# A change to a kernel

A Trainium2 kernel in raw Bass. Each change is traced through the code before it is run; then its result is given, and at the end why.

## The inputs

From the reference program:

~~~python
D_MODEL = 1024
BATCH = 1
SEQ = 256
DEPTH = 2
CHUNK = 64
EPS = 1e-6
ROPE_BASE = 10000.0
RET_HEADS = 4
RET_DIM = 128
RET_VDIM = 128
ATT_HEADS = 8
ATT_DIM = 64
ATT_LEFT_CHUNKS = 8
REL_CLIP = 128
REL_SIZE = CHUNK - 1 + REL_CLIP + 1
SB_HEADS = 16
SB_DIM = 64
SB_BLOCK = 128
N_EXPERTS = 16
N_GROUPS = 4
TOP_K = 2
D_EXPERT = 512
N_EVEN = (DEPTH + 1) // 2
N_ODD = DEPTH // 2
RET_W = RET_HEADS * RET_DIM
RET_VW = RET_HEADS * RET_VDIM
ATT_W = ATT_HEADS * ATT_DIM
EVEN_IN = 2 * RET_W + 2 * RET_VW + 3 * ATT_W
EVEN_MIX = RET_VW + ATT_W
EVEN_SPLITS = (RET_W, 2 * RET_W, 2 * RET_W + RET_VW, 2 * RET_W + 2 * RET_VW,
               2 * RET_W + 2 * RET_VW + ATT_W, 2 * RET_W + 2 * RET_VW + 2 * ATT_W)
SB_W = SB_HEADS * SB_DIM
ODD_IN = 3 * SB_W
HEAD_DIM = 64
ROPE_DIM = HEAD_DIM // 4
ROPE_THETA = 500000.0
Q_BLOCK = 128
FOX_HEADS = D_MODEL // (2 * HEAD_DIM)
NSA_HEADS = D_MODEL // (2 * HEAD_DIM)
NSA_KV_GROUPS = 2
NSA_HPG = NSA_HEADS // NSA_KV_GROUPS
def setup_inputs(seed=0):
    out = dict(first_inputs(seed))
    for name, value in second_inputs(seed + 1).items():
        if name != "x":
            out[name + "_2"] = value
    return out
def setup_inputs(seed=0):
    import zlib
    import numpy as np
    out = dict(_drawn_inputs(seed))
    spreads = {}
    factors = {'att_q_norm_g': 8.0,
     'att_k_norm_g': 3.837,
     'ev_cmp_pos_k_2': 29.431,
     'ev_cmp_pos_v_2': 4.089,
     'od_lambda_2': 8.0,
     'od_subln_g_2': 64.0,
     'att_rel_bias': 3.241}
    for name, (base, spread) in spreads.items():
        noise = np.random.default_rng([zlib.crc32(name.encode()), seed]).standard_normal(out[name].shape)
        drawn = base * np.exp(spread * noise) if base else spread * noise
        out[name] = __import__('jax').numpy.asarray(drawn.astype(out[name].dtype))
    for name, factor in factors.items():
        out[name] = (out[name] * factor).astype(out[name].dtype)
    return out
~~~

## The kernel

This version passes the check below. Parts that the changes do not touch are left out, as marked.

~~~python
import concourse.bass as bass
from concourse import mybir
from contextlib import ExitStack
import numpy as np
F32 = mybir.dt.float32
F32R = mybir.dt.float32r
I32 = mybir.dt.int32
ALU = mybir.AluOpType
ACT = mybir.ActivationFunctionType
AX = mybir.AxisListType
S, D = 256, 1024
TB = S // 128
KD = D // 128
CHUNK = 64
RET_HEADS, RET_DIM = 4, 128
ATT_HEADS = 8
HD = 64
EXPERTS, GROUPS, PER_GROUP, D_EXP = 16, 4, 4, 512
D_FF = 2816
EVEN_IN, ODD_IN, EV_IN, OD_IN = 3584, 3072, 2848, 3072
MEM_HEADS, MEM_W = 4, 256
CMP_N = 15
SLOTS = 128
RING = 3
TILE = 2048
SPLITS = 3
NEG = -1.0e30
EPS = 1e-6
# ... lines 29 to 35 stand in the diff
EVEN_ORDER = [0, 1, 4, 5, 2, 6, 3]
PASS_TILES = 6 * PER_GROUP
NORMED = {"ev_in": 9, "od_in": 19}
EV_ORDER = [3, 4, 5, 0, 1, 2]
class Count:
    def __init__(self, sem, at=0):
        self.sem, self.at, self.n = sem, at, 0
    def up(self):
        self.n += 1
        return self.sem, 1
    def now(self):
        return self.sem, self.at + self.n
class Plan:
    def __init__(self):
        self.tiles, self.chunks, self.turns, self.splits = [], [], {}, []
        self.pe_tiles = self.halves = 0
        self.evac = {"act": 0, "dve": 0}
        self.loads = [0] * RING
        self.others = {"ada": 0, "mem": 0, "sum": 0}
        self.n_turns = 0
    def tile(self, user="pe", split=True):
        n = len(self.tiles)
        self.loads[n % RING] += 16
        t = dict(n=n, slot=n % RING, loaded=self.loads[n % RING], user=user, size=TILE)
        if user == "pe":
            t["order"] = self.pe_tiles
            self.pe_tiles += 1
            if split:
                t["split"] = len(self.splits)
                self.splits.append(n)
        else:
# ... lines 67 to 91 left out
def make_plan():
    p = Plan()
    st = {"ada": [], "mem": []}
# ... lines 95 to 100 left out
                then()
        st.setdefault(name, []).append((ts, [p.chunk(ts[1], tb == 1, evac) for tb in range(TB)]))
    def proj(name, cols, evac):
        for j in range(-(-cols // 512)):
            group(name, evac, min(512, cols - 512 * j))
    def ada(count):
        for _ in range(count):
            j = len(st["ada"])
            st["ada"].append(p.tiles_of(2, user="sum" if j in SUMMED else "ada"))
            if j + 1 == IN_SPLITS[0]:
                st["ada"] += [None] * len(IN_SPLITS)
                p.others["ada"] += 2 * len(IN_SPLITS)
    def mem():
        st["mem"].append(p.tile(user="mem"))
    def experts(l):
        st[f"moe{l}"] = p.tiles_of(PASSES * PASS_TILES)[0]
    def feed_forward(l):
        st[f"ffn{l}"] = p.tiles_of(3 * FFN_STEPS)[0]
        p.evac["dve"] += 4
    def cross(l):
        t = p.tile()
        st[f"caq{l}"] = (t, [p.chunk(t, i == 1, "act") for i in range(2)])
        t = p.tile()
        st[f"cao{l}"] = (t, [p.chunk(t, i == 3, "dve") for i in range(4)])
    ada(ADA_FIRST)
    for l in range(2):
        p.turn(f"mem{l}", KD)
    p.turn("a0h1", KD)
    for j in range(7):
        group("even_in", "act")
# ... lines 131 to 137 stand in the diff
    experts(0)
    p.turn("a1h1", KD)
    for j in range(6):
        group("odd_in", "act", then=mem if j == 1 else lambda: None)
        ada(1 <= j <= ADA_ODD)
    p.turn("a1qk", 16)
    ada(ADA_A1)
    proj("odd_out", D, "dve")
    (first, low_banks), (second, high_banks) = st["odd_out"]
    for x, y in zip(low_banks, high_banks):
        p.chunks[x], p.chunks[y] = {**p.chunks[y], "q": x}, {**p.chunks[x], "q": y}
    st["odd_out"] = [(first, high_banks), (second, low_banks)]
    p.turn("a1raw", 2)
    experts(1)
    def compress():
        st["cmp"] = p.tiles_of(2, split=False)
    for j in EV_ORDER:
        group("ev_in", "act", min(512, EV_IN - 512 * j), compress if j == EV_ORDER[-1] else lambda: None)
    (_, before_last), last_two = st["ev_in"][-2][0], st["ev_in"][-1][0]
    p.used_in_order([*st["cmp"], before_last, *last_two])
    p.turn("b0sparse", 8)
    p.turn("b0forget", 8)
    proj("ev_out", D, "dve")
    mem()
    cross(0)
    mem()
    feed_forward(0)
    proj("od_in", OD_IN, "act")
    p.turn("b1q", 8)
    p.turn("b1k", 8)
# ... lines 168 to 171 left out
    assert len(st["ada"]) == 24
    return p, st
def build(nc, a, out):
# ... lines 175 to 177 left out
    with ctx:
# ... lines 179 to 234 left out
        before = CS[:, 128:256]
        strict = CS[:, 128:512]
        upto = CS[:, 512:640]
        after = CS[:, 640:768]
# ... lines 239 to 260 left out
        PS = ctx.enter_context(nc.psum_tensor("banks", [128, 8, 512], F32))
# ... lines 262 to 279 left out
        mod_ready = sem("mod_in_psum")
        mod_taken = sem("mod_taken")
# ... lines 282 to 359 left out
        FHH, FHL = PARTS[:, 4096:4608], PARTS[:, 4608:5120]
        END_HIGH, END_LOW = SCRR[:, 0:512], SCRR[:, 512:1024]
        def y_high(y, h):
            if isinstance(y, int) and y == PASSES:
                return OVER_YH[:, 512 * h:512 * (h + 1)]
            return YH[:, bass.ds(y * D + h * 512, 512)]
        def y_low(y, h):
            if isinstance(y, int) and y == PASSES:
                return NH[h][:, 0:512]
            return YL[h][:, bass.ds(y * 512, 512)]
        def scatter_bank(l, c):
            return 4 + (c + 2 * l) % 4
        def slot(n):
            return W[:, n % RING, :]
        def cols(w, lo, n, k0=0, k=KD):
            return w.rearrange("(k p) n -> p k n", p=128)[:, k0:k0 + k, lo:lo + n]
        def high(s):
            return HI[:, s % SPLITS, :]
        def low(s):
            return LO[:, s % SPLITS, :]
        def half_of(ap, i, size=TILE):
            return ap[:, i * size // 2:(i + 1) * size // 2]
        def pair(n, k):
            s = tiles[n]["split"]
            return [ap.rearrange("p (k n) -> p k n", k=k) for ap in (high(s), low(s))]
        HIGH_AHEAD, LOW_AHEAD = {"a0": (), "b0": ()}, {"a0": (), "b0": ()}
        PASS_ORDER = [("g", 0), ("u", 0), ("g", 1), ("u", 1), ("d", 0), ("g", 2), ("u", 2), ("d", 1),
                      ("g", 3), ("u", 3), ("d", 2), ("d", 3)]
        PLACE = {x: i for i, x in enumerate(PASS_ORDER)}
        STICKS = 8
# ... lines 390 to 395 stand in the diff
        def stick_logs_at(t):
            return AUX[:, 768 * (t % 2):768 * (t % 2 + 1)].rearrange("p (e n) -> p e n", e=2)
        def stick_probs_at(t):
            return AUX[:, 1536 + 768 * (t % 2):2304 + 768 * (t % 2)].rearrange("p (e n) -> p e n", e=2)
        W2K, W2V = W2[:, 0:128], W2[:, 128:192]
        TAIL = PR[:, TB * EV_IN:]
        CT, VC, VB = TAIL[:, 0:256], TAIL[:, 256:384], TAIL[:, 384:896]
        KC = TAIL[:, 1182:1246].rearrange("p (g c) -> p g c", g=2)
        KD4 = NB[:, :, 512:1024].rearrange("p t (x n) -> p t x n", x=4)
        XS = [NB[:, i, 0:512].rearrange("p (k n) -> p k n", k=16) for i in range(2)]
        XP = [NB[:, 1, 512 + 128 * i:640 + 128 * i] for i in range(2)]
        CP = NB[:, 0, 512:768].rearrange("p (t n) -> p t n", t=TB)
        PCT = TAIL[:, 926:1182]
        negsel = AUX[:, 0:1024].rearrange("p (h n) -> p h n", h=8)
        GT = ST[:, 264:312].rearrange("p (t n) -> p t n", t=TB)
        DIAG = PR[:, 6144:6400].rearrange("p (t n) -> p t n", t=TB)
        JUNK = [PR[:, 2048 + 512 * i:2560 + 512 * i] for i in range(4)]
        class Pairs:
            def __init__(self, name, P=None):
                self.name, self.wide = name, name[:2] == "ca"
                self.keys = [256, 256] if self.wide else [128, 256]
                self.width = sum(self.keys)
                self.first, self.first_out, count, self.out_banks = {
                    "a0": (0, 0, 4, [2, 3]), "b0": (4, 4, 12, [6, 7]), "ca0": (16, 12, 2, [6, 7]),
                    "ca1": (18, 14, 2, [6, 7])}[name]
                self.first_wide = {"ca0": 0, "ca1": 2}.get(name, 0)
                self.score_sets = 1 if name == "a0" else 2
                self.weight_sets = 2 if self.wide else 3
                self.deep = name != "a0"
                self.lag = 2 if self.deep else 1
# ... lines 426 to 506 left out
        def _(eng):
            def free(n, i):
                if n >= RING:
# ... lines 510 to 516 left out
                    else:
                        eng.wait_ge({"ada": ada_used, "mem": mem_used}[old["user"]], old["order"] + 1)
# ... lines 519 to 528 left out
            def ada(count=1):
                for _ in range(count):
                    j = loaded_chunks[0]
                    loaded_chunks[0] += 1
                    group(st["ada"][j], a["ada_w"][j // 12, j % 12])
# ... lines 534 to 580 left out
                                eng.wait_ge(ovf[l]["used"], n - RING + 1)
                            eng.dma_start(slot(n).rearrange("p (x n) -> p x n", x=2),
                                          whole(expert_source(l, kind, group, e, half)))\
                                .then_inc(ovf_loaded[l][n % RING], 16)
                    eng.wait_ge(ovf[l]["used"], PASS_TILES)
            def feed_forward(l):
                base = st[f"ffn{l}"]
                up, down = [a["ffn_wg_2"][l], a["ffn_wu_2"][l]], a["ffn_wd_2"][l]
                def source(i, s):
                    return up[i][s] if i < 2 else down[s - 1]
                for i in range(2):
                    load(base + i, source(i, 0))
                first_split = tiles[base]["split"]
                if tiles[base - 1]["user"] == "mem":
                    eng.wait_ge(mem_used, tiles[base - 1]["order"] + 1)
                with eng.Fori(0, (FFN_STEPS - 1) // 2) as it:
                    for j in range(6):
                        n = base + 2 + j
                        src = source(j % 3, it * 2 + 1 + j // 3)
                        for x in range(2):
                            eng.wait_ge(split_ready, 2 * (first_split + 2 + j - RING) + x + 1 + it * 12)
                            load_half(n, x, src)
                load(base + 3 * FFN_STEPS - 1, down[FFN_STEPS - 1])
            def cross(l):
                load(st[f"caq{l}"][0], a["ca_wq_2"][l])
                load(st[f"cao{l}"][0], a["ca_wo_2"][l])
            ada(ADA_FIRST)
            for j in range(7):
                group(st["even_in"][j][0], a["even_w_in"][EVEN_ORDER[j]])
                ada(ADA_EVEN.count(j))
            for n in range(len(IN_SPLITS)):
# ... lines 612 to 618 stand in the diff
            for j in range(6):
                if j == 1:
                    load(st["odd_in"][1][0][0], a["odd_w_in"][1, 0])
                    overflow(0)
                    mem()
                    eng.wait_ge(moe["scattered"], 1)
                    load(st["odd_in"][1][0][1], a["odd_w_in"][1, 1])
                else:
                    group(st["odd_in"][j][0], a["odd_w_in"][j])
                ada(1 <= j <= ADA_ODD)
            ada(ADA_A1)
            stream("odd_out", a["odd_w_out"])
            experts(1)
            for j, (ts, _) in enumerate(st["ev_in"]):
                w = a["ev_w_in_last"] if EV_ORDER[j] == EV_IN // 512 else a["ev_w_in_2"][EV_ORDER[j]]
                if j in (1, 5):
                    load(ts[0], w[0])
                    if j == 1:
                        overflow(1)
                    else:
                        for i, name in enumerate(("ev_cmp_w1_k_2", "ev_cmp_w1_v_2")):
                            load(st["cmp"][i], a[name])
                    load(ts[1], w[1])
                else:
                    group(ts, w)
            stream("ev_out", a["ev_w_out_2"])
            mem()
            cross(0)
            mem()
            feed_forward(0)
            stream("od_in", a["od_w_in_2"])
# ... lines 650 to 658 left out
        def _(eng):
# ... lines 660 to 780 left out
            def group(ts, qs, n, fresh, halfway=None, amid=None, by_half=False, done=0):
                for i, t in list(enumerate(ts))[done:]:
                    if i and halfway is not None:
                        halfway()
# ... lines 785 to 805 left out
            def project(name, width=lambda j: 512, between=lambda j: None, fresh=None, halfway=lambda j: None, state=None,
                        amid=lambda j, i: None, by_half=False, begun=False):
                for j, (ts, qs) in enumerate(st[name]):
                    if j == 0 and state is not None:
                        group_of_state(ts, qs, width(j), state)
                    else:
                        group(ts, qs, width(j), None if j else fresh, lambda: halfway(j), lambda i: amid(j, i),
                              by_half and j == 0, int(begun and j == 0))
                    between(j)
            def ada_part(j, i, bank):
# ... lines 816 to 820 left out
                else:
                    t = st["ada"][j][i]
# ... lines 823 to 829 left out
            def ada_parts(j, bank):
                for i in range(2):
                    ada_part(j, i, bank)
            def modulate(j, bank, after=0, at=0):
                acc, bank = ACC[j % 2], B[bank]
                if j in SUMMED:
                    column = ones[:, 0:1]
                    eng.wait_ge(ada_summed, 2 * (tiles[st["ada"][j][1]]["order"] + 1))
                else:
                    column = one_in_32
                    eng.wait_ge(ada_copied, STRIPS.index(j) + 1)
                if after:
                    eng.wait_ge(mod_taken, after)
                if (j % 12) // 2 in (2, 5):
                    mm = eng.matmul(bank[:, :], column.to_broadcast([128, 128]), acc, start=True, stop=True)
                else:
                    for i in range(4):
                        mm = eng.matmul(bank[:, at + i:at + i + 1], acc[:, i * 128:(i + 1) * 128], column,
                                        start=True, stop=True)
                mm.then_inc(mod_ready, 1)
# ... lines 850 to 869 left out
            def attention(pairs, between=lambda t: None, first=lambda t: None, clear=lambda t: None):
# ... lines 871 to 920 left out
                for t in range(n + 2):
# ... lines 922 to 935 left out
                    between(t)
# ... lines 937 to 1064 left out
            def scatter(m, l, high, taken, sources, between=lambda again: None):
# ... lines 1066 to 1081 left out
                between(open_first)
# ... lines 1083 to 1116 left out
            def route(l):
# ... lines 1118 to 1131 left out
                if l == 0:
                    ada_parts(15, 3)
# ... lines 1134 to 1142 left out
            def experts(l):
                route(l)
                base = st[f"moe{l}"]
                if l == 0:
                    modulate(15, 6, at=260)
# ... lines 1148 to 1175 left out
            ada_parts(0, 4)
            eng.wait_ge(consts_loaded, CONSTS)
            turn_normed("mem0")
            ada_parts(1, 5)
            modulate(0, 6)
# ... lines 1181 to 1183 left out
            ada_parts(2, 4)
            modulate(1, 7)
            stay_busy(0, 2)
            ada_part(3, 0, 5)
            modulate(2, 6, 1)
# ... lines 1189 to 1191 left out
            modulate(3, 7, 2)
# ... lines 1193 to 1214 left out
                eng.matmul(b[:, at:at + 128], s_[:, 0:128], v(0), start=True, stop=True)
                eng.matmul(b[:, at + 128:at + 256], s_[:, 128:256], v(0), start=True, stop=False)
                eng.matmul(b[:, at + 128:at + 256], s_[:, 256:384], v(1), start=False, stop=True).then_inc(ret_values, 1)
            def in_even(j):
                if j in (2, 3, 5):
                    c = {2: 4, 3: 5, 5: 6}[j]
                    modulate(c, 2 + c % 2, c - 1)
                if j == 3:
                    eng.wait_ge(heads_rotated, 1)
                    for x in range(4):
                        turn_a0(x, 256 * x)
                if j == 5:
                    eng.wait_ge(a0_normed, 1)
                    for x in range(4):
                        turn_a0(4 + x, 2048 + 256 * x)
                    eng.wait_ge(mod_taken, 7)
                    eng.wait_ge(pieces_taken, 4)
                    for h in range(2):
                        retention_scores(h)
            def within_even(j):
                if j == 6:
                    eng.wait_ge(pieces_taken, 8)
                    for h in range(2, RET_HEADS):
                        retention_scores(h)
            project("even_in", fresh=by_pair, between=in_even, halfway=within_even, by_half=True)
            eng.wait_ge(copied["act"], chunks[st["even_in"][5][1][1]]["done"])
            ada_parts(8, 6)
            for h in range(RET_HEADS):
                retention_values(h)
            modulate(7, 7, 7)
# ... lines 1245 to 1252 stand in the diff
                    eng.wait_ge(a0_mixed, 1)
                    for k in range(RET_HEADS):
                        for tb in range(TB):
                            at = S * (k % 2) + 128 * tb
                            block, by = of_normed(k, tb)
                            mm = eng.transpose(B[2 + k // 2][:, at:at + 128], block, by)
                        if k % 2:
                            mm.then_inc(feature_turned, 2)
            attention(Pairs("a0", P0), in_a0, clear=lambda t: features_wait(2) if t < 2 else None)
            eng.wait_ge(mod_taken, 13)
# ... lines 1263 to 1271 stand in the diff
            experts(0)
            eng.wait_ge(moe["multiplied"], 2)
            mem_steps(16, [half_of(B[5], i, 512) for i in range(2)])
            turn_normed("a1h1", (2, 2, 2, 2))
            def in_odd(j):
                if 2 <= j:
                    modulate(14 + j, 2 + j % 2, 13 + j)
            def within_odd(j):
                if j == 0:
                    eng.wait_ge(mem_taken, 1)
            project("odd_in", fresh=by_pair, between=in_odd, halfway=within_odd)
            eng.wait_ge(mod_taken, 20)
            P1 = pview(ODD_IN)
            eng.wait_ge(copied["act"], chunks[st["odd_in"][-1][1][-1]]["done"])
            stay_busy(0, 4)
            turn("a1qk", lambda i, tb: P1[:, tb, i * 128:(i + 1) * 128])
            turns_taken("a1qk")
            def stick_scores(t):
                b = stick_banks(t)
                for e in range(2):
                    eng.matmul(b[:, e, :], stick_ident, stick_mask, start=True, stop=False, skip_group_check=True)
                for to, keys, asks in ((slice(0, 256), slice(0, 128), slice(0, 256)),
                                       (slice(256, 384), slice(128, 256), slice(128, 256))):
                    for e in range(2):
                        rows = slice(HD * e, HD * (e + 1))
                        mm = eng.matmul(b[:, e, to], QK[rows, 8 + t, keys], QK[rows, t, asks], start=False, stop=False,
                                        skip_group_check=True)
                return mm
            eng.wait_ge(consts_made, STICK_MADE)
            for t in range(STICKS + 2):
                if t < STICKS:
                    if t >= STICK_SETS:
                        eng.wait_ge(stick_probs, t - STICK_SETS + 1)
                    stick_scores(t).then_inc(stick_scored, 1)
                if 1 <= t <= STICKS:
                    stay_busy(4, 9 if t == 1 else 0)
                    eng.wait_ge(stick_logs, t)
                    b, L = stick_banks(t - 1), stick_logs_at(t - 1)
                    for e in range(2):
                        eng.matmul(b[:, e, :], minus_upto, L[:, e, :], start=False, stop=False, skip_group_check=True)
                        mm = eng.matmul(b[:, e, 128:256], minus_ones, L[:, e, 256:384], start=False, stop=True,
                                        skip_group_check=True)
                    mm.then_inc(stick_summed, 1)
                if t >= 2:
                    eng.wait_ge(stick_probs, t - 1)
                    if t >= 3:
                        eng.wait_ge(stick_split, t - 2)
                    A = stick_probs_at(t - 2)
                    for e in range(2):
                        h, rows = 2 * (t - 2) + e, slice(HD * e, HD * (e + 1))
                        v = [P1[:, jb, 2048 + HD * h:2048 + HD * (h + 1)] for jb in range(TB)]
# ... lines 1323 to 1330 stand in the diff
            wh, wl = [ap(tiles[first_tile]["split"]).rearrange("p (k n) -> p k n", k=4) for ap in (high, low)]
            for tb, q in enumerate(first_chunks):
                bank_free(q)
                mm = products(B[4 + q % 4][:, :], [(tokens(k, tb), (wh[:, k, :], wl[:, k, :])) for k in range(4)], stop=False)
            mm.then_inc(*used.up())
            eng.wait_ge(mod_taken, 24)
            eng.wait_ge(stick_split, STICKS)
            project("odd_out", begun=True, halfway=lambda j: turn_first_halves(1) if j else shift_products(1))
            experts(1)
            P2 = pview(EV_IN)
            LF = ST[:, 0:256].rearrange("p (t n) -> p t n", t=TB)
            HC = ST[:, 0:60]
            def sparse_source(i, tb):
                return P2[:, tb, 1544 + i * 128:1672 + i * 128] if i < 4 else KD4[:, tb, i - 4, :]
            def in_ev(j):
                if j == 3:
                    eng.wait_ge(heads_rotated, 2)
                    turn("b0sparse", sparse_source)
                if j == 4:
                    for i in range(2):
                        eng.wait_ge(cmp_dve, 2 + i)
                        mm = eng.matmul(B[2 + i][:, 128:160], XP[i], sum4, start=True, stop=True)
                    mm.then_inc(cmp_pe, 1)
            def amid_ev(j, i):
                if (j, i) == (4, 1):
                    eng.wait_ge(gates_copied, 1)
                    eng.wait_ge(cmp_dve, 1)
                    for i, t in enumerate(st["cmp"]):
                        loaded(t)
                        w1 = slot(t).rearrange("p (k n) -> p k n", k=16)
                        for k in range(16):
# ... lines 1362 to 1383 left out
            project("ev_in", lambda j: min(512, EV_IN - 512 * EV_ORDER[j]), in_ev, None, within_ev, after_experts(1), amid_ev)
# ... lines 1385 to 1416 left out
            project("ev_out")
# ... lines 1418 to 1518 left out
            project("od_in", halfway=within_od, state=fed)
# ... lines 1520 to 1527 left out
            project("od_out", fresh=lambda k: features_wait(), amid=lambda j, i: turn_heads(1) if (j, i) == (0, 0) else None)
# ... lines 1529 to 1531 left out
        def _(eng):
# ... lines 1533 to 1700 left out
            def attention(pairs, ahead=(), between=lambda t: None):
# ... lines 1702 to 1721 left out
                for t in range(n + 1 + pairs.lag):
# ... lines 1723 to 1735 left out
                    between(t)
# ... lines 1737 to 1835 left out
            def experts(l):
# ... lines 1837 to 1844 left out
                if l == 0:
                    copy_ada(15, 3)
# ... lines 1847 to 1871 left out
            def copy_ada(j, bank):
                eng.wait_ge(ada_used, 2 * (STRIPS.index(j) + 1))
                eng.activation(ACC[j % 2], B[bank][:, :], ACT.Copy).then_inc(ada_copied, 1)
# ... lines 1875 to 1906 left out
                at = 512 * EVEN_ORDER[j]
                splits(min(end - 1, tiles[ts[1]]["split"] + 3))
                if j == 4:
                    root(32, HD)
                for tb, q in enumerate(qs):
                    eng.wait_ge(by_name[chunks[q]["ready"][0]], chunks[q]["ready"][1])
                    if j in (2, 3):
                        eng.activation(a0_squares(tb, j), B[4 + q % 4][:, :], ACT.Square).then_inc(a0_squared, 1)
                    eng.activation(P0[:, tb, at:at + 512], B[4 + q % 4][:, :], ACT.Silu if j == 6 else ACT.Copy)\
                        .then_inc(copied["act"], 1)
                if j == 3:
                    for x in range(4):
                        take_a0(x)
                if j == 5:
                    for x in range(4):
                        take_a0(4 + x, AG[:, x // 2:x // 2 + 1])
                    splits(end)
            copy_ada(8, 6)
            for h in range(RET_HEADS):
                eng.wait_ge(ret_values, 2 * (h // 2) + 2)
                for tb in range(TB):
                    at = 256 * (h % 2) + 128 * tb
                    eng.activation(P0[:, tb, 128 * h:128 * (h + 1)], B[2 + h // 2][:, at:at + 128], ACT.Square,
                                   accum_out=VAR[:, 4 * tb + h:4 * tb + h + 1]).then_inc(ret_squared, 1)
            eng.wait_ge(ret_squared, TB * RET_HEADS)
            take_root(VAR, 8, RET_DIM)
            def in_a0(t):
                if t == 1:
                    for i in range(2):
                        features[0] += 2
# ... lines 1937 to 1943 stand in the diff
                if t in (3, 4):
                    split_half()
# ... lines 1946 to 1951 stand in the diff
            splits(tiles[st["moe0"]]["split"] + 1)
            take_first_halves(0)
            norm_and_take_raw(0)
            experts(0)
            norm_x(2)
            eng.wait_ge(scales_ready, 4)
            take_turned("a1h1", feature, lambda i: (SCL[:, 2, i:i + 1], MOD[:, 1, i:i + 1]), True)
            take_mem(0, B[5].rearrange("p (a n) -> p a n", a=2))
            P1 = pview(ODD_IN)
            take_project("odd_in", lambda j, tb: P1[:, tb, j * 512:(j + 1) * 512],
                         tiles[st["odd_in"][-1][0][1]]["split"] + 1)
            take_turned("a1qk", lambda i: QK[:, i, :], lambda i: (HD ** -0.5, None) if i < 8 else None)
            eng.preload_act_table_set("natural_log_exp_and_others")
            for t in range(STICKS + 3):
                if t < STICKS:
                    eng.wait_ge(stick_scored, t + 1)
                    g = stick_logs_at(t)
                    eng.activation(g, stick_banks(t), ACT.Abs).then_inc(*done.up())
                    eng.wait_ge(*done.now())
                    eng.activation(g, g, ACT.Exp, scale=-1.0).then_inc(*done.up())
                    eng.wait_ge(*done.now())
                    eng.activation(g, g, ACT.Ln, bias=1.0).then_inc(stick_log, 1)
                if 1 <= t <= STICKS:
                    eng.wait_ge(stick_summed, t)
                    if t >= 3:
                        eng.wait_ge(stick_valued, t - 2)
                    eng.activation(stick_probs_at(t - 1), stick_banks(t - 1), ACT.Exp).then_inc(stick_probs, 1)
                if 2 <= t < STICKS + 2:
                    eng.wait_ge(stick_valued, t - 1)
                    eng.activation(HH[:, t - 2, :], B[6][:, 0:S], ACT.Copy).then_inc(stick_high, 1)
# ... lines 1982 to 2032 left out
            def cross(l):
# ... lines 2034 to 2042 left out
                attention(Pairs(f"ca{l}"), between=lambda t: warm(ACT.Sqrt) if t == 2 else None)
# ... lines 2044 to 2132 left out
        def _(eng):
# ... lines 2134 to 2214 left out
            def fold_gains(l):
                eng.wait_ge(scales_ready, 3 * l + 2)
                V(RWG, RW[:, :, :], wide(SCL[:, 2 * l + 1, :].unsqueeze(2), 128, KD, EXPERTS), ALU.mult).then_inc(*vec.up())
                eng.tensor_copy(ROUTER_SHIFT, B[2][:, 0:EXPERTS]).then_inc(scales_ready, 1)
# ... lines 2219 to 2228 left out
            def project(name, end=len(plan.splits), between=lambda j: None, before=lambda j: None):
                for j, (ts, _) in enumerate(st[name]):
                    before(j)
                    splits(min(end, tiles[ts[1]]["split"] + 3))
                    between(j)
# ... lines 2234 to 2330 left out
            def low_state(gain, units, between=lambda u: None):
                for u in units:
# ... lines 2333 to 2339 left out
                    between(u)
# ... lines 2341 to 2361 left out
            def attention(pairs, ahead=(), between=lambda t: None, divided=lambda t: None):
# ... lines 2363 to 2388 left out
                for t in range(n + 2 + pairs.lag):
# ... lines 2390 to 2410 left out
                    between(t)
# ... lines 2412 to 2445 left out
            def copy_ada(j, bank):
                eng.wait_ge(ada_used, 2 * (STRIPS.index(j) + 1))
                eng.tensor_copy(ACC[j % 2], B[bank][:, :]).then_inc(ada_copied, 1)
            ada_at = [0]
            def ada_steps(count):
                for _ in range(count):
                    n, k = divmod(ada_at[0], KD)
                    ada_at[0] += 1
                    j = SUMMED[n]
                    acc, t = ACC[j % 2], tiles[st["ada"][j][k // 4]]
                    w = slot(t["n"]).rearrange("p (k n) -> p k n", k=4)[:, k % 4]
                    if k % 2 == 0:
                        eng.wait_ge(w_loaded[t["slot"]][k % 4 // 2], t["loaded"])
                    if k == 0:
                        eng.wait_ge(mod_ready, j - 1)
                        ins = eng.tensor_scalar(acc, w, CF[:, 0:1], None, ALU.mult)
                    else:
                        if k % 2 == 0:
                            eng.wait_ge(ada_summed, 4 * n + k // 2)
                        else:
                            settle()
                        ins = eng.scalar_tensor_tensor(out=acc, in0=w, scalar=CF[:, k:k + 1], in1=acc, op0=ALU.mult,
                                                       op1=ALU.add)
                    ins.then_inc(*(vec.up() if k % 2 == 0 else (ada_summed, 1)))
            ada_taken = [0]
            def ada_take(j, bank, at=0):
                l, i = j // 12, j % 12
                if i == 4:
                    eng.wait_ge(gates_loaded, 16 * (l + 1))
                eng.wait_ge(mod_ready, j + 1)
                bank, to = B[bank], MOD[:, l, 4 * i:4 * i + 4]
                ada_taken[0] += 1
                if i // 2 in (2, 5):
                    g = GB[:, int(i // 2 == 5), (i % 2) * 512:(i % 2 + 1) * 512]
                    V(g, bank[:, :], g, ALU.add).then_inc(mod_taken, 1)
                else:
                    V(to, bank[:, at:at + 4], ABF[:, l, 4 * i:4 * i + 4], ALU.add).then_inc(mod_taken, 1)
                if i in (3, 9):
                    n = 2 * l + i // 6
                    eng.wait_ge(mod_taken, ada_taken[0])
                    at = 8 + 24 * (i // 6)
                    eng.scalar_tensor_tensor(out=SCL[:, n, :], in0=MOD[:, l, at:at + 8], scalar=1.0, in1=GM[:, n, :],
                                             op0=ALU.add, op1=ALU.mult).then_inc(scales_ready, 1)
# ... lines 2489 to 2664 left out
            def experts(l):
# ... lines 2666 to 2668 left out
                if l == 0:
                    ada_take(15, 6, 260)
# ... lines 2671 to 2694 left out
            copy_ada(0, 4)
# ... lines 2696 to 2699 left out
            copy_ada(1, 5)
            ada_take(0, 6)
            take_turned("mem1", lambda i: MEM_HT[1][:, i, :], lambda i: (GM[:, 11, i:i + 1], None))
            eng.wait_ge(turned, turns["mem1"][0] + KD)
            copy_ada(2, 4)
            eng.wait_ge(x_loaded, 16)
            normalise(lambda tb: X[:, tb, :])
            ada_take(1, 7)
            ada_take(2, 6)
            copy_ada(3, 5)
            split_half()
            ada_take(3, 7)
# ... lines 2712 to 2715 left out
            def in_even(j):
                if j in (2, 3, 5):
                    c = {2: 4, 3: 5, 5: 6}[j]
                    ada_take(c, 2 + c % 2)
# ... lines 2720 to 2736 left out
                                                    AX.X, ALU.add)
                    ins.then_inc(var_ready, 1)
                if j == 4:
                    root(32)
                    eng.wait_ge(copied["act"], chunks[st["even_in"][3][1][1]]["done"])
                    for tb in range(TB):
                        q = P0[:, tb, 2048:3072].rearrange("p (h n) -> p h n", h=16)
                        ins = V(q, q, wide(RSD[:, 16 * tb:16 * tb + 16].unsqueeze(2), 128, 16, HD), ALU.mult)
                    ins.then_inc(a0_normed, 1)
            splits(tiles[st["even_in"][0][0][1]]["split"] + 1)
            project("even_in", tiles[st["even_in"][-1][0][1]]["split"], in_even,
                    lambda j: ada_steps(KD) if j in ADA_EVEN else None)
            eng.wait_ge(late_loaded, BIAS)
            for h in range(RET_HEADS):
                if h == 2:
                    splits(tiles[st["even_in"][-1][0][1]]["split"] + 1)
                eng.wait_ge(ret_scores, h + 1)
                V(SCR[:, h, :], B[(2, 3, 0, 1)[h]][:, 0:384], SCR[:, h, :], ALU.mult).then_inc(ret_decayed, 1)
            eng.wait_ge(bias_masked, 1)
            ada_take(7, 7)
            def in_a0(t):
                if t == 0:
                    root(8)
                    eng.wait_ge(copied["act"], chunks[st["even_in"][-1][1][-1]]["done"])
                    for h in range(RET_HEADS):
                        for tb in range(TB):
                            at = 256 * (h % 2) + 128 * tb
                            ins = eng.scalar_tensor_tensor(out=NB[:, tb, 128 * h:128 * (h + 1)], in0=B[2 + h // 2][:, at:at + 128],
                                                           scalar=RSD[:, 4 * tb + h:4 * tb + h + 1],
                                                           in1=P0[:, tb, 1536 + 128 * h:1664 + 128 * h], op0=ALU.mult, op1=ALU.mult)
# ... lines 2767 to 2774 stand in the diff
                        parts[0] += 2
                        eng.wait_ge(features_high, parts[0])
                        hl, hh = [ap[:, 2 * i:2 * i + 2, :].rearrange("p k n -> p (k n)") for ap in (HL, HH)]
                        V(hl, B[2 + i][:, :], hh.bitcast(F32), ALU.subtract).then_inc(features_split, 2)
# ... lines 2779 to 2784 stand in the diff
                          lambda j: None if j else fold_gains(0))
            norm_and_take_raw(0)
            experts(0)
            norm_x()
            take_turned("a1h1", feature, lambda i: (SCL[:, 2, i:i + 1], MOD[:, 1, i:i + 1]), True)
            def in_odd(j):
                if j >= 2:
                    ada_take(14 + j, 2 + j % 2)
            eng.tensor_scalar(minus_upto, before, 1.0, None, ALU.subtract).then_inc(*vec.up())
            eng.tensor_scalar(minus_ones, ones, -1.0, None, ALU.mult).then_inc(*vec.up())
            eng.tensor_copy(stick_ident, ident).then_inc(*vec.up())
            eng.tensor_scalar(stick_mask, strict, 1.0, 2.0 ** 100, ALU.subtract, ALU.mult).then_inc(*vec.up())
            settle()
            eng.memset(FINI[:, :], 0.0).then_inc(consts_made, 1)
            project("odd_in", tiles[st["odd_in"][-1][0][1]]["split"] + 1, in_odd,
                    lambda j: ada_steps(KD) if 1 <= j <= ADA_ODD else None)
            take_turned("a1qk", lambda i: QK[:, i, :], lambda i: (HD ** -0.5, None) if i < 8 else None)
            for t in range(STICKS + 3):
                if t < STICKS:
                    eng.wait_ge(stick_log, t + 1)
                    g = stick_logs_at(t)
                    eng.scalar_tensor_tensor(out=g, in0=stick_banks(t), scalar=0.0, in1=g, op0=ALU.max, op1=ALU.add)\
                       .then_inc(stick_logs, 1)
                    ada_steps(2)
                if 2 <= t < STICKS + 2:
# ... lines 2810 to 2820 stand in the diff
            norm_and_take_raw(1)
            experts(1)
            POSF = SCR[:, 0, 64:66]
            ANG, N_, CSB = SCR[:, 0, 0:32], SCR[:, 0, 32:64], SCR[:, 4, 0:32]
            a4 = ANG.rearrange("p (c t n) -> p c t n", c=2, t=TB)
            TWO_PI = 2.0 * np.pi
            MAGIC = 12582912.0
            c1 = 6.28125
            c2 = 0.0019350051879882812
            c3 = TWO_PI - c1 - c2
            def turns_off(c_):
                settle()
                eng.scalar_tensor_tensor(out=ANG, in0=N_, scalar=-float(c_), in1=ANG, op0=ALU.mult, op1=ALU.add)\
                   .then_inc(*vec.up())
            def angles(u):
                if u == 8:
                    eng.tensor_copy(POSF, PI[:, :]).then_inc(*vec.up())
                    settle()
                    for c in range(2):
                        V(a4[:, c], wide(POSF.unsqueeze(2), 128, TB, 8), wide(inv_freq.unsqueeze(1), 128, TB, 8), ALU.mult)\
                            .then_inc(*vec.up())
                if u == 9:
                    settle()
                    for c in range(2):
                        n_, x_ = N_.rearrange("p (c n) -> p c n", c=2)[:, c], ANG.rearrange("p (c n) -> p c n", c=2)[:, c]
                        eng.tensor_scalar(n_, x_, 1.0 / TWO_PI, 0.25 * (1 - c), ALU.mult, ALU.add).then_inc(*vec.up())
                if u in (10, 11):
                    settle()
                    eng.tensor_scalar(N_, N_, (MAGIC, -MAGIC)[u - 10], None, ALU.add).then_inc(*vec.up())
                if u in (12, 13, 14):
                    turns_off((c1, c2, c3)[u - 12])
# ... lines 2852 to 3103 left out
            project("od_in", tiles[st["od_in"][-1][0][1]]["split"] + 2, in_od, before_od)
# ... lines 3105 to 3193 left out
    at = len(lead)
# ... lines 3195 to 3230 left out
    at = np.clip(np.arange(S)[:, None] - np.arange(S)[None, :], -(CHUNK - 1), 128) + CHUNK - 1
# ... lines 3232 to 3248 left out
~~~

## The check

Each version is built for the chip and then run in the instruction-level simulator with its race detector on. The run must end, and the outputs must be finite and agree with the reference within bounds. A version can fail by a data race, a semaphore race, a deadlock, NaN or inf, wrong values, a read of memory that it has not written, or a refusal by the build. The simulator fills memory that was never written with NaN and refuses most reads of bytes that still belong to an earlier tile. The race detector takes semaphore waits and drains, with what follows from them, as order. Queue order serves between TensorE's matmuls and transposes, except in the row-tile case below; on another engine it does not order a compute instruction's write after an earlier compute instruction's read, whatever the distance. It also counts as data races, when nothing orders them, two engines on one PSUM bank and 32-partition quadrant, reads included; two matmuls from different row tiles of one tiling mode into one bank and quadrant; and two Pool instructions in which different Q7 cores both read or both write the same 16 partitions, the cores being counted from each operand's start partition. A wait on an engine's compute instruction covers its earlier compute instructions. Most reads of SBUF or PSUM bytes last written under another tensor's name are refused, padding included.

## Change 1, to the kernel above

~~~diff
--- before.py
+++ after.py
@@ -29,7 +29,7 @@
 FFN_STEP = 256
 FFN_STEPS = D_FF // FFN_STEP
 PASSES = GROUPS
-ADA_FIRST, ADA_EVEN, ADA_A0, ADA_OUT, ADA_ODD, ADA_A1 = 4, (1, 2, 4, 5), 3, 2, 4, 4
+ADA_FIRST, ADA_EVEN, ADA_A0, ADA_OUT, ADA_ODD, ADA_A1 = 4, (1, 2, 4, 5), 2, 2, 5, 3
 SUMMED = (4, 5, 6, 7, 16, 17, 18, 19, 20, 21, 22, 23)
 IN_SPLITS = (8, 9, 10)
 MEM_ORDER = [("k", 0), ("v", 0), ("v", 1), ("k", 1)]
@@ -131,7 +131,7 @@
         ada(ADA_EVEN.count(j))
     ada(ADA_A0)
     for j in range(2):
-        ada(j)
+        ada(2 * j)
         group("even_out", "dve")
     ada(ADA_OUT - 1)
     p.turn("a0raw", 2)
@@ -390,6 +390,7 @@
         STICK_SETS = 3
         minus_upto, minus_ones = SCR[:, 0, 0:128], SCR[:, 0, 128:256]
         stick_ident, stick_mask = PARTS[:, 4096:4224], PARTS[:, 4224:4608]
+        LAST_CHUNKS = {1: 20, 4: 21, 6: 22, 8: 23}
         def stick_banks(t):
             at = 2 * (t % STICK_SETS)
             return PS[:, at:at + 2, 0:384]
@@ -612,7 +613,7 @@
                 ada_in_splits(n)
             ada(ADA_A0)
             for j in range(2):
-                ada(j)
+                ada(2 * j)
                 group(st["even_out"][j][0], a["even_w_out"][j])
             ada(ADA_OUT - 1)
             experts(0)
@@ -1245,8 +1246,9 @@
             eng.wait_ge(ada_copied, STRIPS.index(8) + 1)
             ada_parts(9, 6)
             def in_a0(t):
-                modulate(8 + t, 7 if t <= 4 else 1, 8 + t if t <= 4 else 0)
-                if t <= 3:
+                if t <= 4:
+                    modulate(8 + t, 7, 8 + t)
+                if t <= 2:
                     eng.wait_ge(ada_copied, STRIPS.index(9 + t) + 1)
                     ada_parts(10 + t, 6)
                 if t == 1:
@@ -1263,9 +1265,11 @@
             def within_out(j):
                 if j == 0:
                     eng.wait_ge(out_split, PAIR_OUTS["a0"])
+                    ada_parts(13, 1)
                     ada_parts(14, 0)
                     shift_products(0)
                 else:
+                    modulate(13, 1)
                     modulate(14, 1, at=4)
                     turn_first_halves(0)
             project("even_out", halfway=within_out)
@@ -1323,8 +1327,8 @@
                         eng.matmul(B[6][rows, 0:256], v[0], A[:, e, 0:256], start=True, stop=False)
                         mm = eng.matmul(B[6][rows, 128:256], v[1], A[:, e, 256:384], start=False, stop=True)
                     mm.then_inc(stick_valued, 1)
-                if t in (2, 4, 6, 8):
-                    modulate(19 + t // 2, 7, 19 + t // 2)
+                if t in LAST_CHUNKS:
+                    modulate(LAST_CHUNKS[t], 7, LAST_CHUNKS[t])
             stay_busy(0, 4)
             (first_tile, _), first_chunks = st["odd_out"][0]
             split(first_tile)
@@ -1937,7 +1941,7 @@
                         eng.wait_ge(feature_turned, features[0])
                         eng.activation(HH[:, 2 * i:2 * i + 2, :].rearrange("p k n -> p (k n)"), B[2 + i][:, :], ACT.Copy)\
                             .then_inc(features_high, 2)
-                if t <= 3:
+                if t <= 2:
                     copy_ada(10 + t, 6)
                 if t == 3:
                     eng.wait_ge(ada_used, 2 * (STRIPS.index(IN_SPLITS[-1]) + 1))
@@ -1946,6 +1950,7 @@
             copy_ada(9, 6)
             attention(Pairs("a0", P0), HIGH_AHEAD["a0"], in_a0)
             splits(tiles[st["even_out"][-1][0][1]]["split"])
+            copy_ada(13, 1)
             copy_ada(14, 0)
             take_project("even_out", None, tiles[st["even_out"][-1][0][1]]["split"] + 1)
             square_first_halves(0)
@@ -2767,8 +2772,8 @@
                     ins.then_inc(a0_mixed, 1)
                 if t in (4, 5):
                     split_half()
-                if t <= 5:
-                    ada_take(8 + t, 7 if t <= 4 else 1)
+                if t <= 4:
+                    ada_take(8 + t, 7)
             def low_in_a0(t):
                 if t == 2:
                     for i in range(2):
@@ -2779,6 +2784,7 @@
             attention(Pairs("a0", P0), LOW_AHEAD["a0"], in_a0, low_in_a0)
             def in_even_out(j):
                 if j:
+                    ada_take(13, 1)
                     ada_take(14, 1, 4)
                     splits(tiles[st["moe0"]]["split"] + 1)
             add_projected("even_out", 0, tiles[st["even_out"][-1][0][1]]["split"] + 1, in_even_out,
@@ -2810,11 +2816,11 @@
                     eng.wait_ge(stick_high, t - 1)
                     V(HL[:, t - 2, :], B[6][:, 0:S], HH[:, t - 2, :].bitcast(F32), ALU.subtract).then_inc(stick_split, 1)
                 if t < STICKS:
-                    ada_steps(2)
+                    ada_steps(1)
                 if t == STICKS:
                     splits(at_split[0] + 1)
-                if t in (2, 4, 6, 8):
-                    ada_take(19 + t // 2, 7)
+                if t in LAST_CHUNKS:
+                    ada_take(LAST_CHUNKS[t], 7)
                 if t > STICKS:
                     splits(at_split[0] + 1)
             add_projected("odd_out", 0, behind=lambda j: None if j else fold_gains(1))
~~~

### Trace

1. Hunks in order.
- Constants: ADA_A0 3→2, ADA_ODD 4→5, ADA_A1 4→3; these place the ada weight tiles in the RING=3 slots of `W`.
- Plan and loader: `ada(j)` becomes `ada(2 * j)` before even_out group j.
- `LAST_CHUNKS = {1: 20, 4: 21, 6: 22, 8: 23}`, a Python dict.
- PE `in_a0`: `modulate` only for t≤4 (bank 7), `ada_parts` only for t≤2 (bank 6).
- PE `within_out`: adds `ada_parts(13, 1)` at j=0 and `modulate(13, 1)` at j=1, PSUM bank 1.
- PE stick loop: `modulate(20, 7, 20)` moves from t=2 to t=1.
- ACT: `copy_ada(10 + t, 6)` for t≤2; `copy_ada(13, 1)` added before `copy_ada(14, 0)`; writes `ACC[1]`, semaphore `ada_copied`.
- DVE: `ada_take(13, 1)` moves from a0 t=5 to even_out j=1; second `ada_steps` in the stick loop 2→1; `ada_take(20, 7)` at t=1.

2. Chunk count in the plan. Old: 4 first (0-3), 4 even (4-7), 8-10 through IN_SPLITS, A0 gives 11,12,13, `ada(1)` gives 14, `ada(ADA_OUT - 1)` gives 15, odd 16-19, A1 20-23. New: A0 gives 11,12, `ada(2)` gives 13,14 between the even_out groups, then 15, odd j=1..5 gives 16-20, A1 gives 21-23. The total is 24, so `assert len(st["ada"]) == 24` holds, and plan and loader carry the same edit.

3. DVE step count. SUMMED has 12 chunks of KD=8 steps: 96. Even: 32 steps. Odd: 5×8=40, total 72. Stick: 8×(2+1)=24, total 96, n ends at 11. After trip t the count is 72+3(t+1). Chunk 21 covers steps 72-79 and ends at t=2 (81). Chunk 22 covers 80-87: step 80 at t=2 second call, end at t=5 (90). Chunk 23 covers 88-95: step 88 at t=5 first call, end at t=7.

4. Stick-loop waits on `mod_ready`, from `if k == 0: eng.wait_ge(mod_ready, j - 1)`. Modulate j brings `mod_ready` to j+1.
- Chunk 20 (odd j=5, before): needs 19, modulate 18, issued by PE `in_odd(4)`; it needs `mod_taken` 17 and the chunk-18 sum, both earlier on DVE. Its tiles precede odd_in group 5 in the ring, which matches `before(j)` coming ahead of `splits`.
- Chunk 21 (DVE t=0): needs 20, modulate 19 in `in_odd(5)`.
- Chunk 22 (DVE t=2): needs 21, modulate 20 at PE t=1, which needs `mod_taken` 20 and the chunk-20 sum, both finished before the loop.
- Chunk 23 (DVE t=5): needs 22, modulate 21 at PE t=4. That needs the chunk-21 sum (DVE t=2) and `mod_taken` 21 (`ada_take(20, 7)`, DVE t=1). Of DVE's counts PE t=4 otherwise waits on `stick_logs` 4 and `stick_split` 2, issued at DVE t=3.
- Modulate 22 at PE t=6 needs DVE t=5 steps and take 21 at DVE t=4. Modulate 23 at PE t=8 needs DVE t=7. DVE t=6 and t=8 takes wait on PE t=6 and t=8, which need `stick_logs` 6, 8 and `stick_split` 4, 6, all issued before those takes.
No cycle appears. Bank 7 is guarded by `mod_taken` ≥ j before each write and `mod_ready` j+1 before each take.

5. Ring order in a0 and even_out. Tiles 13 and 14 now follow both tiles of even_out group 0. PE consumes them in `halfway` of group 0, between its tile 0 and tile 1. Their slots free when the tiles three back are used: chunk 12's second tile, then even_out tiles 0 and 1 through their splits, then chunk 13's first tile. ACT issues `splits(tiles[st["even_out"][-1][0][1]]["split"])` before `copy_ada(13, 1)`: that end includes group 1's first tile, which is loaded only after tile 13b's slot... counting: order is o0a, o0b, 13a, 13b, 14a, 14b, o1a. Tile o1a reuses the slot of 13b, freed by `ada_used`, which PE raises in `ada_parts(13, 1)`. Whether `ada_part` waits on an ACT copy stands in lines 816 to 829, which are left out. The explicit `eng.wait_ge(ada_copied, ...)` lines before `ada_parts` elsewhere are absent from `within_out`, so nothing printed closes a cycle.

6. `ACC` write after read. `copy_ada(13, 1)` writes `ACC[1]`, last read by modulate 11 (PE t=3). It waits on `ada_used` from `ada_parts(13)`, a later PE instruction, and a wait on an engine's compute instruction covers its earlier compute instructions. `copy_ada(14, 0)` writes `ACC[0]` after modulate 12 in the same way. Chunk 15's copy into `ACC[1]` waits on `ada_parts(15, 3)` in `route`, after modulate 13 on PE. These are ordered.

7. Bank 1, PE write at j=0. `ada_parts(13, 1)` follows `eng.wait_ge(out_split, PAIR_OUTS["a0"])`. Earlier readers of bank 1 include the retention decay and a0 attention scores; the lines tying `out_split` to the last score read are left out. The same wait opens bank 0 for chunk 14.

8. Bank 1, ACT read against PE write. `copy_ada(13, 1)` reads `B[1][:, :]`. `modulate(13, 1)` writes columns 0:4 (13%12=1, 1//2=0) only after `wait_ge(ada_copied, STRIPS.index(13) + 1)`. `ada_copied` still counts in order 12, 13, 14. This pair is ordered.

9. Bank 1, DVE read against PE write. PE at j=1 issues `modulate(13, 1)` and then `modulate(14, 1, at=4)`. Both have `after=0`, so `if after: eng.wait_ge(mod_taken, after)` is skipped. Modulate 13 raises `mod_ready` to 14. DVE `ada_take(13, 1)` waits only for `mod_ready` 14 and reads `bank[:, 0:4]`, all 128 partitions. Modulate 14 (14%12=2, 2//2=1) writes bank 1 columns 4:8 with four matmuls, waiting only on `ada_copied` for chunk 14, which ACT raises independently of DVE. Does DVE wait on something later from PE before the take? `in_even_out(1)` runs in `add_projected`, whose body is left out. For j=1 it passes `ada_take(14, 1, 4)` next, and PE follows modulate 14 with `turn_first_halves(0)`, which needs group 0's results from DVE; the take likely sits before group 1's additions, on the printed pattern of `between`. The PE instructions DVE can have waited on (group 0 chunks) precede both modulates. In the old code take 13 ran at a0 t=5 and only take 14, waiting on `mod_ready` 15, read bank 1 here. The Trainium skill, "PSUM — Partial Sum Buffer", states that two engines on one bank and quadrant collide even on disjoint columns. The DVE read of columns 0:4 and the PE write of columns 4:8 have no order on the printed lines.

10. Remaining places. `eng.wait_ge(mod_taken, 13)` after a0 is met by takes 0-12. `fold_gains(0)` needs `scales_ready` 2, raised at take 9. No operand type or allocation changes, so the build has nothing new to refuse.

11. Weighing. Counts agree and no deadlock follows from the printed lines. The unordered pair on bank 1, `ada_take(13, 1)` against `modulate(14, 1, at=4)`, stands whatever the schedule, unless the unseen `add_projected` adds a later PE wait. The forecast is a PSUM bank race in even_out j=1.

Verdict before the run: it fails with a data race (chance of passing: 30 in 100).

### Result

The version failed with a data race.

~~~text
PsumBankConflict: PSUM bank conflict (core 0): DVE READ(banks) and the earlier PE WRITE(banks) both use PSUM bank 1, partitions 0-31, and nothing orders them: the earlier instruction is PE instruction #730 and engine DVE is only synchronized with PE instructions through #726.
Prior Instruction I-2587 :  PE Matmult out=[dt.float32@banks_set+519:[[4096, 128], [1, 1]]] in=[dt.float32@constants_set+1508:[[1541, 128], [1, 1]], dt.float32@row_gains_set+2432:[[3072, 128], [1, 128]]] start_tensor_calc=True stop_tensor_calc=True tile_size=(128, 128) tile_position=(0, 0)  update:S[mod_in_psum]++1
Current Instruction I-10776 : DVE TensorTensor wait:S[mod_in_psum]>=14 out=[dt.float32@modulation_set+52:[[96, 128], [1, 4]]] in=[dt.float32@banks_set+512:[[4096, 128], [1, 4]], dt.float32@ada_bias_features_set+52:[[96, 128], [1, 4]]] op=AluOpType.add  update:S[mod_taken]++1
~~~

## Trying a fix

Step 9 found this fault. DVE I-10776, waiting for `mod_in_psum` ≥ 14, is `ada_take(13, 1)`. PE I-2587, writing `banks_set+519`, column 7, is the last matmul of `modulate(14, 1, at=4)`. A repair must hold that write until `mod_taken` reaches 14.

~~~diff
--- before.py
+++ after.py
@@ -1271,5 +1271,5 @@
                 else:
                     modulate(13, 1)
-                    modulate(14, 1, at=4)
+                    modulate(14, 1, 14, at=4)
                     turn_first_halves(0)
             project("even_out", halfway=within_out)
~~~

Takes 0 to 13 bring `mod_taken` to 14, so every matmul of chunk 14 follows the DVE read of bank 1. The new risk is a cycle, but take 13 needs only `modulate(13, 1)`, and the message shows DVE synchronized only through #726, before #730. The moved stick-loop chunks keep their counts and guards. A later fault that this stop hid is the main remaining risk. Chance of passing: 82 in 100.

The patched version passed the check.

The run confirms the wait and shows no cycle; the patched version was not run on a chip. It cures the fault: the four matmuls of `modulate(14, 1, 14, at=4)` follow take 13. The forecast's "every matmul of chunk 14" is false: those of `ada_parts(14, 0)` come earlier and need no such order. Given up is the overlap of take 13 with those four and what TensorE issues next. The sentence that a repair must hold that write is too strict: had take 13 waited for `mod_in_psum` ≥ 15 instead, its read would have been ordered after the four matmuls, which write other columns. That version was not run.

## Why change 1 failed

The rule comes from the Trainium skill, "PSUM — Partial Sum Buffer", and the simulator's message agrees with it: two engines may not use one bank and quadrant at once, even on disjoint columns.

The passing kernel has `modulate(14, 1, at=4)` without that wait too. There take 13 ran at t=5 of a0, likely covered by `eng.wait_ge(out_split, PAIR_OUTS["a0"])`, whose increments are left out.

A chip is exposed too: by that page, an overlap raises a collision error and the reader mostly gets wrong data.

The trace in hindsight. Step 9 decided it: it named the pair, the skipped `mod_taken` wait and the bank rule. One reason in step 4 is false: chunk 20's tiles do not precede odd_in group 5 in the ring but follow it, since `ada(1 <= j <= ADA_ODD)` comes after `group` at j=5 in plan and loader. `before(5)` still fits, because the look-ahead `splits(min(end, tiles[ts[1]]["split"] + 3))` of group 4 reaches group 5's tiles first. The verdict does not rest on it.

Steps 5, 7 and 9 leaned on left-out lines: step 5 on `ada_part`, step 7 on what raises `out_split`, and step 9 on `add_projected` and on what `turn_first_halves(0)` needs.

The message settles the doubt of steps 9 and 11: at the take VectorE had no later order from TensorE, so `add_projected` adds none. The run reached modulate 14, so step 5's possible cycle did not occur. The patched version keeps every line that steps 3 to 7 examine, and its pass clears their conclusions in the simulator only. No second fault showed.

To carry over. When a move puts two TensorE writes into one PSUM bank and quadrant and another engine reads the first result, check that waits, direct or through other engines, order the second write after the read, or, where the columns are disjoint, the read after the second write. Disjoint columns alone give no protection.
